# A change to a kernel

A Trainium2 kernel in raw Bass. Each change is traced through the code before it is run; then its result is given, and at the end why.

## The inputs

From the reference program:

~~~python
D_MODEL = 2048
BATCH = 1
SEQ = 256
DEPTH = 1
ATT_HEAD_DIM = 128
ATT_HEADS = D_MODEL // ATT_HEAD_DIM
ATT_KV_HEADS = ATT_HEADS // 4
ATT_GROUP = ATT_HEADS // ATT_KV_HEADS
WINDOW = 128
BLOCK = 128
ROPE_THETA = 10000.0
RWKV_HEAD_DIM = 64
RWKV_HEADS = D_MODEL // RWKV_HEAD_DIM
RWKV_DIM = RWKV_HEADS * RWKV_HEAD_DIM
DECAY_LORA = max(32, int(round(1.8 * D_MODEL ** 0.5 / 32)) * 32)
ICLR_LORA = max(32, int(round(1.8 * D_MODEL ** 0.5 / 32)) * 32)
GATE_LORA = max(32, int(round(0.6 * D_MODEL ** 0.8 / 32)) * 32)
D_FF = 4 * D_MODEL
NORM_EPS = 1e-6
GN_EPS = 64e-5
MASK_VALUE = -1e30
Q_COLS = ATT_HEADS * ATT_HEAD_DIM
KV_COLS = ATT_KV_HEADS * ATT_HEAD_DIM
SHIFT_SIZES = [RWKV_DIM, RWKV_DIM, RWKV_DIM, DECAY_LORA, DECAY_LORA, ICLR_LORA, ICLR_LORA, GATE_LORA]
SHIFT_COLS = sum(SHIFT_SIZES)
IN_SIZES = [Q_COLS, KV_COLS, KV_COLS, SHIFT_COLS, D_MODEL, D_MODEL]
IN_COLS = sum(IN_SIZES)
kernel_name = 'hybrid_swa_rwkv7_sandwich_block'
def setup_inputs(seed: int = 0) -> dict:
    key = jax.random.key(seed)
    ks = jax.random.split(key, 26)
    f32 = jnp.float32
    nrm = lambda k, shape, scale: scale * jax.random.normal(k, shape, f32)
    gain = lambda k: 1.0 + 0.05 * jax.random.normal(k, (DEPTH, D_MODEL), f32)
    return {
        'x': jax.random.normal(ks[0], (BATCH, SEQ, D_MODEL), f32),
        'norm_pre_mix': gain(ks[1]),
        'w_in': nrm(ks[2], (DEPTH, D_MODEL, IN_COLS), D_MODEL ** -0.5),
        'mu_shift': jax.random.uniform(ks[3], (DEPTH, SHIFT_COLS), f32),
        'attn_sink': nrm(ks[4], (DEPTH, ATT_HEADS), 0.5),
        'w0_fwd': jax.random.uniform(ks[5], (DEPTH, RWKV_DIM), f32, -4.0, 0.5),
        'w_up_fwd': nrm(ks[6], (DEPTH, DECAY_LORA, RWKV_DIM), 0.1),
        'w0_bwd': jax.random.uniform(ks[7], (DEPTH, RWKV_DIM), f32, -4.0, 0.5),
        'w_up_bwd': nrm(ks[8], (DEPTH, DECAY_LORA, RWKV_DIM), 0.1),
        'a0_fwd': nrm(ks[9], (DEPTH, RWKV_DIM), 0.1),
        'a_up_fwd': nrm(ks[10], (DEPTH, ICLR_LORA, RWKV_DIM), 0.1),
        'a0_bwd': nrm(ks[11], (DEPTH, RWKV_DIM), 0.1),
        'a_up_bwd': nrm(ks[12], (DEPTH, ICLR_LORA, RWKV_DIM), 0.1),
        'g_up': nrm(ks[13], (DEPTH, GATE_LORA, RWKV_DIM), GATE_LORA ** -0.5),
        'k_k': 0.85 + nrm(ks[14], (DEPTH, RWKV_DIM), 0.05),
        'k_a': 1.0 + nrm(ks[15], (DEPTH, RWKV_DIM), 0.05),
        'r_k': nrm(ks[16], (DEPTH, RWKV_DIM), 0.1),
        'ln_x_gain': gain(ks[17]),
        'ln_x_bias': nrm(ks[18], (DEPTH, RWKV_DIM), 0.01),
        'w_out': nrm(ks[19], (DEPTH, D_MODEL, D_MODEL), D_MODEL ** -0.5),
        'norm_post_mix': gain(ks[20]),
        'norm_pre_ffn': gain(ks[21]),
        'w_ffn_up': nrm(ks[22], (DEPTH, D_MODEL, D_FF), D_MODEL ** -0.5),
        'w_ffn_down': nrm(ks[23], (DEPTH, D_FF, D_MODEL), D_FF ** -0.5),
        'norm_post_ffn': gain(ks[24]),
    }
def setup_inputs(seed=0):
    import zlib
    import numpy as np
    out = dict(_drawn_inputs(seed))
    spreads = {}
    factors = {'attn_sink': 8.0, 'a0_fwd': 2.713, 'a0_bwd': 2.847, 'k_k': 3.049, 'ln_x_bias': 8.0}
    for name, (base, spread) in spreads.items():
        noise = np.random.default_rng([zlib.crc32(name.encode()), seed]).standard_normal(out[name].shape)
        drawn = base * np.exp(spread * noise) if base else spread * noise
        out[name] = __import__('jax').numpy.asarray(drawn.astype(out[name].dtype))
    for name, factor in factors.items():
        out[name] = (out[name] * factor).astype(out[name].dtype)
    return out
~~~

## The kernel

This version passes the check below. Parts that the changes do not touch are left out, as marked.

~~~python
from contextlib import ExitStack
import numpy as np
import concourse.bass as bass
from concourse import mybir
D = 2048
T = 256
P = 128
KT = D // P
HD = 128
KVH = 4
GRP = 4
PAIRS = D // P
# ... lines 13 to 19 left out
LV = 7
Q0, K0, V0 = 0, D, D + 512
# ... lines 22 to 32 left out
class Sig:
    def __init__(self, sem, per=1, base=0):
        self.sem, self.per, self.base = sem, per, base
    def n(self, count):
        return self.base + count
    def at(self, i, k=None):
        return self.base + self.per * i + (self.per if k is None else k)
    def before(self, i):
        return self.base + self.per * i
# ... lines 42 to 73 left out
def block_kernel(nc, I, cst_d, csa_d, lm_d, out_d):
    f32, f32r, i32 = mybir.dt.float32, mybir.dt.float32r, mybir.dt.int32
    ACT, ALU, AX = mybir.ActivationFunctionType, mybir.AluOpType, mybir.AxisListType
    w_in, w_out, w_up, w_dn = I["w_in"][0], I["w_out"][0], I["w_ffn_up"][0], I["w_ffn_down"][0]
    ctx = ExitStack()
    with ctx:
        nbuf = [0]
        def sb(name, shape, dt=f32, stack=ctx):
            return stack.enter_context(nc.sbuf_tensor(name, shape, dt))
        def sig(name, per=1):
            return Sig(ctx.enter_context(nc.semaphore(name)), per)
        raw = sb("raw", [P, 4, 2048])
        whi = sb("whi", [P, 2, 2048], f32r)
        wlo = sb("wlo", [P, 2, 2048], f32r)
        xT = sb("xT", [P, KT, 2, T], f32r)
        cst = sb("cst", [P, C_END])
        lmk = sb("lmk", [P, 2, LV, P], mybir.dt.float16)
        pA = sb("pA", [P, 112])
        pB = sb("pB", [P, 112])
# ... lines 93 to 98 stand in the diff
        mixers = ExitStack()
        mrg = sb("mrg", [P, KT, T], stack=mixers)
        lact = sb("lact", [P, 4, T], stack=mixers)
        gact = sb("gact", [P, 2, T], stack=mixers)
        muL = sb("muL", [P, 6], stack=mixers)
        raw4 = sb("raw4", [P, 4, T + 2], stack=mixers)
# ... lines 105 to 111 stand in the diff
        kr = sb("kr", [P, T], stack=att)
        qr = sb("qr", [P, 2, T], stack=att)
        vf = sb("vf", [P, T], stack=att)
        vtok = sb("vtok", [P, 2, HD], stack=att)
        scm = sb("scm", [P, 2, T], stack=att)
        prb = sb("prb", [P, 2, 2, T], stack=att)
# ... lines 118 to 163 left out
        ffn = ExitStack()
        hres = sb("hres", [P, 2, D], stack=ffn)
        acc = sb("acc", [P, 2, D], stack=ffn)
        gain = sb("gain", [P, D], stack=ffn)
# ... lines 168 to 181 stand in the diff
            ga_m=4, lo_nb=1, lo_df=1, lo_sh=1, lo_act=1, lo_fin=1, drv=1, zr=1,
            up_ld=1, sh_nb=1, sh_df=1, shifted=1, gate_t=1, sqd=1, ss=1, ssm=1, rs=1, rrep=1, rbc=1, nkk=1, gg=2,
            kAB=1, rkd=1, lw=1, la=1, lg=1, tws=1, decs=2, tas=1, gups=1, scan=2, inv=2, ar=2, tt=2, bhs=2, km1=2, km2=2,
            khs=2, kbs=1, t2=1, vtp=1, vts=1, gram=8, gmask=8, dt0=2, d0p=2, d0=2, ctm=12, wmm=12, wev=12,
# ... lines 186 to 193 stand in the diff
            "k_r1", "q_r1", "k_r", "q_r", "v_tp", "sc", "sc_m", "esink", "p_tp", "p_T", "o_ev", "ga_m", "lg", "y5", "due", "dum",
            "ye", "rese", "y1", "ym", "y3", "sme", "asc", "kbtp", "gate_t", "shifted", "up_sq", "up_re", "dn", "dn_acc", "o_cp")]
        for x in CHARGED:
            x.base = 1
        U_ATT, U_GA, U_LO, U_RW = 0, 24, 40, 46
        U_OUT = U_RW + 4 * PAIRS
        U_FF = U_OUT + 16
        FCH = 8
# ... lines 202 to 207 left out
        def _(sp):
            def load(u_static, u_count, src, n=P, style="B"):
                slot = u_static % 4
                first_gates = isinstance(u_count, int) and u_count < U_GA + 4
                sp.wait_ge(w_lo.sem, w_lo.n(u_count - (2 if first_gates else 3)))
                if style == "B":
                    dst = raw[:, slot, :].rearrange("p (k c) -> p k c", k=KT)[:, :, 0:n]
                else:
                    dst = raw[:, slot, :].rearrange("p (k c) -> p k c", k=4)
                sp.dma_start(dst, src).then_inc(raw_full[slot].sem, 16)
            def cols(c, n=P):
# ... lines 219 to 232 stand in the diff
            n_prm = 0
            for slot, names in ((0, PARAMS_A), (1, PARAMS_B)):
                row = 0
                for name in names:
                    v = mu[0:3 * D] if name == "mu_shift" else I[name][0]
                    n = v.shape[0] // P
                    sp.dma_start(prow[row:row + n, slot, :], v.rearrange("(t c) -> t c", c=P)).then_inc(s["ld_p"].sem, 16)
                    n_prm += 1
                    row += n
# ... lines 242 to 247 stand in the diff
                sp.dma_start(raw[:, slot, :].rearrange("p (k c) -> p k c", k=KT), cols(c)).then_inc(raw_full[slot].sem, 16)
            with sp.Fori(0, KVH - 1, 1) as i:
# ... lines 250 to 266 left out
            def pair_ups(i):
                if not isinstance(i, int) or i > 0:
                    sp.wait_ge(s["lg"].sem, s["lg"].before(i))
                for j, name in enumerate(("w_up_fwd", "w_up_bwd", "a_up_fwd", "a_up_bwd")):
                    sp.dma_start(upw[0:DL, j, :], I[name][0][:, bass.ds(P * i, P)]).then_inc(s["up_ld"].sem, 16)
                sp.dma_start(upg[:], I["g_up"][0][:, bass.ds(P * i, P)].rearrange("(k p) c -> p k c", p=P)).then_inc(s["up_ld"].sem, 16)
            pair_units(0)
            sp.wait_ge(s["ga_m"].sem, s["ga_m"].n(16))
            sp.wait_ge(s["o_ev"].sem, s["o_ev"].n(16))
# ... lines 276 to 281 left out
            def out_units(i, u0, wt, rows):
                for j in range(8):
                    nblk, kc = j // 4, j % 4
                    load(u0 + j, 8 * i + u0 + j, wt[kc * 512:(kc + 1) * 512, bass.ds(512 * nblk + 1024 * i, 512)]
                         .rearrange("(k p) c -> p k c", p=P), style="A")
            with sp.Fori(0, 2, 1) as i:
                out_units(i, U_OUT, w_out, D)
            sp.wait_ge(s["mg_lo"].sem, s["mg_lo"].n(16))
            sp.dma_start(hres[:], I["x"][0].rearrange("(b p) c -> p b c", p=P)).then_inc(s["ld_h"].sem, 16)
            sp.dma_start(gain[:], I["norm_post_mix"].partition_broadcast(P)[:, 0, :]).then_inc(s["ld_g"].sem, 16)
            with sp.Fori(0, FCH, 1) as i:
                for j in range(8):
                    load(U_FF + j, 16 * i + U_FF + j, w_up[:, bass.ds(P * j + 1024 * i, P)].rearrange("(k p) c -> p k c", p=P))
                for j in range(8):
# ... lines 296 to 302 stand in the diff
                sp.dma_start(out_d[0][b * P:(b + 1) * P, :], acc[:, b, :]).then_inc(s["done"].sem, 16)
            sp.wait_ge(s["done"].sem, s["done"].n(32))
        @block.scalar
        def _(act):
            A = nc.scalar
            def cut_hi(u_static, u, half=None):
                if half == 1:
                    A.activation(whi[:, u_static % 2, 1024:], raw[:, u_static % 4, 1024:], ACT.Copy).then_inc(w_hi.sem, 1)
                    return
                slot = u_static % 4
                step = u - u_static
                act.wait_ge(raw_full[slot].sem, raw_full[slot].n(raw_count(u_static) + step * 4))
                if u_static >= 2:
                    act.wait_ge(w_used.sem, w_used.n(u - 1))
                if half is None:
# ... lines 318 to 332 stand in the diff
                if u_static >= 2:
                    act.wait_ge(w_used.sem, w_used.n(u_static + 6 * i - 1))
                A.activation(whi[:, u_static % 2, :], raw[:, slot, :], ACT.Copy).then_inc(w_hi.sem, 1)
            def evacuate(j, g, u_static, u):
                act.wait_ge(w_used.sem, w_used.n(u + 1))
                bank = PB[u_static % 2]
                if j == 1:
                    act.wait_ge(s["v_tp"].sem, s["v_tp"].before(g))
                    A.activation(vf[:], bank[:, 0:T], ACT.Copy).then_inc(d_evac.sem, 1)
                    return
                if j == 0:
                    act.wait_ge(s["q_r1"].sem, s["q_r1"].before(g))
# ... lines 345 to 349 left out
                A.activation(tokA[64:P, 1, :], bank[0:64, 0:T], ACT.Copy).then_inc(d_evac.sem, 1)
            def gate_tanh(j, i):
                u = U_GA + j
                act.wait_ge(w_used.sem, w_used.n(4 * i + u + 1))
                act.wait_ge(s["ga_m"].sem, s["ga_m"].at(i, j))
                A.activation(tokA[:, j % 2, :], PB[u % 2][:, 0:T], ACT.Tanh, scale=0.5).then_inc(d_evac.sem, 1)
            def turned(g, h):
# ... lines 357 to 362 left out
            def exponentials(g, h):
                act.wait_ge(s["neg"].sem, s["neg"].at(g, h + 1))
                act.wait_ge(s["p_tp"].sem, s["p_tp"].at(g, h - 1) if h >= 2 else s["p_tp"].before(g))
                for qb in range(2):
                    x = A.activation(prb[:, h % 2, qb, :], scm[:, qb, :], ACT.Exp, bias=sm[:, 6 + qb:7 + qb],
                                     scale=float(HD) ** -0.5, accum_out=sm[:, 8 + qb:9 + qb])
                x.then_inc(s["ex"].sem, 1)
                A.activation(sm[:, 10:12], sm[:, 4:6], ACT.Exp).then_inc(s["esink"].sem, 1)
            def step(j, g, hg, u_static, i=0):
# ... lines 372 to 382 left out
                if j == 2 and g is not None:
                    act.wait_ge(s["v_tp"].sem, s["v_tp"].at(g))
                    A.activation(vtok[:].rearrange("p a b -> p (a b)"), PB[2][:, 0:T], ACT.Copy).then_inc(s["v_tok"].sem, 1)
                cut_attention(u_static + 2, i)
                h = (j + 3) % 6
                if hg is not None and h < 4:
# ... lines 389 to 394 stand in the diff
                for j in (3, 4, 5):
                    step(j, i, i, j, i)
# ... lines 397 to 408 left out
            for j in range(6):
                u = U_LO + j
                n = DL if j < 4 else P
                act.wait_ge(w_used.sem, w_used.n(u + 1))
# ... lines 413 to 432 left out
            def cut_pair(j, i, half=None):
                if i is not None:
                    cut_hi(U_RW + j + 2, 4 * i + U_RW + j + 2, half)
# ... lines 436 to 455 left out
            def key_parts(n):
                A.activation(kA[:], sh[:, 1, :], ACT.Copy, scale=der[:, bass.ds(64 + n, 1)])
                A.activation(kB[:], sh[:, 1, :], ACT.Copy, scale=der[:, bass.ds(80 + n, 1)]).then_inc(s["kAB"].sem, 1)
                A.activation(rk[:], sh[:, 0, :], ACT.Copy, scale=pB[:, bass.ds(32 + n, 1)]).then_inc(s["rkd"].sem, 1)
            def values(n):
                act.wait_ge(s["ym"].sem, s["ym"].before(n))
                act.wait_ge(s["vtp"].sem, s["vtp"].at(n))
                A.activation(Vt[:].rearrange("p a b -> p (a b)"), PB[5][:, 0:T], ACT.Copy).then_inc(s["vts"].sem, 1)
            def pair(i, n, d1, d2):
                w = lambda name, k=None: act.wait_ge(s[name].sem, s[name].at(i, k))
                act.wait_ge(s["y5"].sem, s["y5"].before(i))
                w("lg")
                A.activation(gup[:], PB[4][:, 0:T], ACT.Copy).then_inc(s["gups"].sem, 1)
                A.activation(gt[:], raw4[:, 3, 1:T + 1], ACT.Tanh, scale=0.5).then_inc(s["gate_t"].sem, 1)
                for d in range(2):
                    w("d0p", d + 1)
                    A.activation(Dm[d][:].rearrange("p a b -> p (a b)"), PB[5 + d][:, :], ACT.Copy).then_inc(s["d0"].sem, 1)
                    cut_pair(1, d1, d)
                for l in range(1, LV):
                    for d in range(2):
                        w("wmm", 2 * (l - 1) + d + 1)
# ... lines 477 to 483 stand in the diff
                if d1 is not None:
                    dense(3, d1)
                for c in range(2):
                    w("rhsm", c + 1)
                    A.activation(rhs[:].rearrange("p a b -> p (a b)"), PB[4][:, 0:T], ACT.Copy).then_inc(s["rhsc"].sem, 1)
                    if c == 0 and n is not None:
                        decays(n)
                    w("um", c + 1)
                    A.activation(U[:, c, :, :].rearrange("p a b -> p (a b)"), PB[5][:, 0:T], ACT.Copy).then_inc(s["ue"].sem, 1)
# ... lines 493 to 505 stand in the diff
                            dense(0, d2)
                    else:
                        cut_pair(0, d2, 0)
                        cut_pair(0, d2, 1)
                act.wait_ge(s["y3"].sem, s["y3"].before(i))
                w("ym")
                A.activation(ysb[:], PB[2][:, 0:T], ACT.Copy).then_inc(s["ye"].sem, 1)
# ... lines 513 to 515 left out
                A.activation(ysq[:], yc[:], ACT.Square).then_inc(s["ysqs"].sem, 1)
# ... lines 517 to 519 left out
                A.activation(yc[:], yc[:], ACT.Identity, scale=pB[:, bass.ds(48 + i, 1)],
                             bias=pB[:, bass.ds(64 + i, 1)]).then_inc(s["y2"].sem, 1)
# ... lines 522 to 530 left out
            A.activation(Vt[:].rearrange("p a b -> p (a b)"), PB[5][:, 0:T], ACT.Copy).then_inc(s["vts"].sem, 1)
# ... lines 532 to 534 left out
            with act.Fori(0, PAIRS - 2, 1) as i:
                pair(i, i + 1, i + 1, i + 2)
            pair(PAIRS - 2, PAIRS - 1, PAIRS - 1, None)
            pair(PAIRS - 1, None, None, None)
            act.wait_ge(w_used.sem, w_used.n(U_OUT))
# ... lines 540 to 547 stand in the diff
                    if j % 4 == 3:
# ... lines 549 to 572 stand in the diff
                    if j < 8:
                        act.wait_ge(w_used.sem, w_used.n(16 * i + u + 1))
                        act.wait_ge(s["up_sq"].sem, s["up_sq"].at(i, j - 1) if j else s["up_sq"].before(i))
                        A.activation(fa[:, j % 2, :], PB[u % 2][:, 0:T], ACT.Relu).then_inc(s["up_re"].sem, 1)
                    if not (last and j >= 14):
                        cut_hi(u + 2, 16 * i + u + 2)
                    if j < 8:
                        act.wait_ge(s["up_sq"].sem, s["up_sq"].at(i, j + 1))
                        if j == 0:
                            act.wait_ge(s["dn"].sem, s["dn"].before(i))
                        A.activation(ft[:, j, 0, :], fs[:, j % 2, :], ACT.Copy).then_inc(s["up_hi"].sem, 1)
# ... lines 584 to 586 left out
            act.wait_ge(s["dn_acc"].sem, s["dn_acc"].n(4 * FCH))
            sumsq(acc, 3, 48)
        @block.vector
        def _(dve):
            V = nc.vector
            def cut_lo(u_static, u, half=None):
                if half != 1:
                    dve.wait_ge(w_hi.sem, w_hi.n(u + 1))
                part = {None: slice(0, 2048), 0: slice(0, 1024), 1: slice(1024, 2048)}[half]
                x = V.tensor_tensor(wlo[:, u_static % 2, part], raw[:, u_static % 4, part], whi[:, u_static % 2, part].bitcast(f32),
                                    ALU.subtract)
                if half != 0:
                    x.then_inc(w_lo.sem, 1)
            def rstd(col, norm, eps=EPS):
                dve.wait_ge(s["n_sq"].sem, s["n_sq"].at(norm))
                V.tensor_reduce(small[:, col + 8:col + 10], small[:, col:col + 8].rearrange("p (b q) -> p b q", b=2), AX.X, ALU.add)\
                    .then_inc(s["n_st"].sem, 1)
# ... lines 604 to 630 stand in the diff
                r1, r2 = (s["k_r1"], s["k_r"]) if j == 0 else (s["q_r1"], s["q_r"])
                m = 1 if j == 0 else j - 1
                dst = kr[:] if j == 0 else qr[:, j % 2, :]
                if j == 0:
                    dve.wait_ge(s["q_r"].sem, s["q_r"].before(g))
# ... lines 636 to 639 left out
                V.tensor_tensor(tokB[:, 1, :], tokA[:, 1, :], sin, ALU.mult).then_inc(r1.sem, 1)
                dve.wait_ge(r1.sem, r1.at(g, m))
                if j == 0:
                    dve.wait_ge(s["sc"].sem, s["sc"].before(g))
                elif j >= 4:
                    dve.wait_ge(s["sc"].sem, s["sc"].at(g, j - 3))
                V.tensor_tensor(dst, tokB[:, 0, :], tokB[:, 1, :], ALU.add).then_inc(r2.sem, 1)
            def gate_product(j, i):
# ... lines 648 to 650 left out
                V.scalar_tensor_tensor(m, tokA[:, j % 2, :], 1.0, m, ALU.add, ALU.mult).then_inc(s["ga_m"].sem, 1)
# ... lines 652 to 738 left out
            def cut_pair(j, i, half=None):
                if i is not None:
                    cut_lo(U_RW + j + 2, 4 * i + U_RW + j + 2, half)
# ... lines 742 to 744 left out
            class Prep:
# ... lines 746 to 755 left out
                def shift(self):
                    w, col = self.w, self.col
# ... lines 758 to 765 left out
                def norm(self):
# ... lines 767 to 772 left out
                def products(self, d):
                    w = self.w
                    w("decs", d + 1)
                    for tb in range(2):
                        src = dec[d][:, P * tb:P * tb + P]
                        if d == 0:
                            x = V.tensor_tensor_scan(Pd[0][:, tb, 1:P + 1], src, zero[:], P0SCALE, ALU.mult, ALU.add)
                        else:
                            x = V.tensor_tensor_scan(Pd[1][:, tb, 0:P][:, ::-1], src[:, ::-1], zero[:], P0SCALE, ALU.mult, ALU.add)
                    inc(x, "scan")
# ... lines 783 to 825 left out
            class Tail:
# ... lines 827 to 843 left out
                def scale(self):
# ... lines 845 to 862 left out
            def pair(i, n, d1, d2):
# ... lines 864 to 866 left out
                for l in range(1, LV):
# ... lines 868 to 870 left out
                    for d in range(2):
                        nn = 2 * (l - 1) + d + 1
                        if l < LV - 1:
                            w("ddm", nn)
                            inc(V.tensor_tensor(part(Dm[d], d), part(Dm[d], d).bitcast(f32), small_(PB[5 if d == 0 else 2]), ALU.add), "dup")
                        w("dtm", nn)
# ... lines 877 to 883 stand in the diff
                        nx.neighbours()
                    elif nx:
# ... lines 886 to 895 left out
                    u2 = U[:, c, :, :].rearrange("p a b -> p (a b)")
                    inc(V.tensor_tensor(u2, PB[5][:, T:2 * T], u2, ALU.add), "due")
# ... lines 898 to 913 stand in the diff
                            nx.modified()
# ... lines 915 to 917 left out
                if nx is None:
# ... lines 919 to 966 left out
            cut_pair(0, 1)
            with dve.Fori(0, PAIRS - 2, 1) as i:
# ... lines 969 to 971 left out
            dve.wait_ge(s["y5"].sem, s["y5"].n(16))
# ... lines 973 to 1002 stand in the diff
                for j in range(16):
                    u = U_FF + j
                    if not (last and j >= 14):
                        cut_lo(u + 2, 16 * i + u + 2)
                    if j < 8:
                        dve.wait_ge(s["up_re"].sem, s["up_re"].at(i, j + 1))
                        V.tensor_tensor(fs[:, j % 2, :], fa[:, j % 2, :], fa[:, j % 2, :], ALU.mult).then_inc(s["up_sq"].sem, 1)
                        dve.wait_ge(s["up_sq"].sem, s["up_sq"].at(i, j + 1))
                        dve.wait_ge(s["up_hi"].sem, s["up_hi"].at(i, j + 1))
                        V.tensor_tensor(ft[:, j, 1, :], fs[:, j % 2, :], ft[:, j, 0, :].bitcast(f32), ALU.subtract).then_inc(s["up_lo"].sem, 1)
                    elif j % 2 == 1:
                        n = (j - 9) // 2
                        dve.wait_ge(s["dn"].sem, s["dn"].at(i, n + 1))
                        for b in range(2):
                            x = V.tensor_tensor(acc[:, b, 512 * n:512 * n + 512], acc[:, b, 512 * n:512 * n + 512], PB[2 + 2 * (n % 3) + b][:, :], ALU.add)
                        x.then_inc(s["dn_acc"].sem, 1)
            with dve.Fori(0, FCH - 1, 1) as i:
# ... lines 1020 to 1025 stand in the diff
                dve.wait_ge(s["f_n"].sem, s["f_n"].n(b + 1))
                V.tensor_tensor(acc[:, b, :], hres[:, b, :], acc[:, b, :], ALU.add).then_inc(s["f_o"].sem, 1)
        @block.gpsimd
        def _(pool):
            Gp = nc.gpsimd
            def power(norm, col):
                pool.wait_ge(s["n_st"].sem, s["n_st"].at(norm))
# ... lines 1033 to 1039 stand in the diff
                w("ssm")
                Gp.tensor_tensor(st[:, 4:8], st[:, 0:4], epsh[:, 0:4], ALU.pow).then_inc(s["rs"].sem, 1)
                incl = (Pd[0][:, :, 1:P + 1], Pd[1][:, :, 0:P])
                excl = (Pd[0][:, :, 0:P], Pd[1][:, :, 1:P + 1])
                pool.wait_ge(s["asc"].sem, s["asc"].before(n))
# ... lines 1045 to 1052 left out
                Gp.tensor_tensor(nb[:, 1, :], km[0][:], km[1][:], ALU.add).then_inc(s["kbs"].sem, 1)
# ... lines 1054 to 1090 left out
        def _(pe):
            M = nc.tensor.matmul
            def unit_b(u_static, u, k0=0, k1=KT):
                if k0 == 0:
                    pe.wait_ge(w_lo.sem, w_lo.n(u + 1))
                bank = PB[u_static % 2]
                hi, lo = whi[:, u_static % 2, :], wlo[:, u_static % 2, :]
                for k in range(k0, k1):
                    h, l = hi[:, P * k:P * k + P], lo[:, P * k:P * k + P]
                    M(bank[:, 0:T], h, xT[:, k, 0, :], start=k == 0, stop=False)
                    M(bank[:, 0:T], h, xT[:, k, 1, :], start=False, stop=False)
                    x = M(bank[:, 0:T], l, xT[:, k, 0, :], start=False, stop=k == KT - 1)
                if k1 == KT:
                    x.then_inc(w_used.sem, 1)
            def unit_a(u_static, u, act_tiles, banks, first, last, done=None):
                pe.wait_ge(w_lo.sem, w_lo.n(u + 1))
                hi, lo = whi[:, u_static % 2, :], wlo[:, u_static % 2, :]
                for k in range(4):
                    t = act_tiles[k]
                    for b in range(2):
                        ah, al = t[:, 0, P * b:P * b + P], t[:, 1, P * b:P * b + P]
                        wh, wl = hi[:, 512 * k:512 * k + 512], lo[:, 512 * k:512 * k + 512]
                        f, e = first and k == 0, last and k == 3
                        M(banks[b][:, :], ah, wh, start=f, stop=False)
                        M(banks[b][:, :], ah, wl, start=False, stop=False)
# ... lines 1116 to 1138 stand in the diff
                pe.wait_ge(s["sc_m"].sem, s["sc_m"].at(g, h - 1) if h >= 2 else s["sc_m"].before(g))
                for qb in range(2):
                    x = M(PB[3 + h % 2][:, T * qb:T * qb + T], qr[:, h % 2, P * qb:P * qb + P], kr[:], start=True, stop=True)
                x.then_inc(s["sc"].sem, 1)
            def turn(g, h):
                pe.wait_ge(s["prn"].sem, s["prn"].at(g, h + 1))
                pe.wait_ge(s["p_T"].sem, s["p_T"].at(g, h) if h else s["p_T"].before(g))
# ... lines 1146 to 1149 left out
            def weigh(g, h):
                pe.wait_ge(s["p_T"].sem, s["p_T"].at(g, h + 1))
                pe.wait_ge(s["v_tok"].sem, s["v_tok"].at(g))
                pe.wait_ge(s["o_ev"].sem, s["o_ev"].at(g, h) if h else s["o_ev"].before(g))
# ... lines 1154 to 1156 left out
            def step(j, g, hg, u_static, i=0):
# ... lines 1158 to 1173 left out
                if hg is not None and h < 4:
                    scores(hg, h)
                unit_b(u_static, u, 8, KT)
# ... lines 1177 to 1183 stand in the diff
                    step(j, i, i, j, i)
                for j in (0, 1, 2):
# ... lines 1186 to 1467 left out
            pe.wait_ge(s["mg_lo"].sem, s["mg_lo"].n(16))
            with pe.Fori(0, 2, 1) as i:
                for j in range(8):
                    n, kc = j // 4, j % 4
                    if kc == 0:
                        pe.wait_ge(s["o_cp"].sem, s["o_cp"].n(2 * i))
                    x = unit_a(U_OUT + j, 8 * i + U_OUT + j, [xT[:, 4 * kc + k, :, :] for k in range(4)], PB[2 * n:2 * n + 2], kc == 0, kc == 3)
# ... lines 1475 to 1487 stand in the diff
                    pe.wait_ge(s["up_lo"].sem, s["up_lo"].at(i, 4 * kc + 4))
                    if kc == 0:
                        pe.wait_ge(s["dn_acc"].sem, s["dn_acc"].at(i, n - 2) if n >= 3 else s["dn_acc"].before(i))
                    x = unit_a(U_FF + 8 + j, 16 * i + U_FF + 8 + j, [ft[:, 4 * kc + k, :, :] for k in range(4)],
                               PB[2 + 2 * (n % 3):4 + 2 * (n % 3)], kc == 0, kc == 1)
# ... lines 1493 to 1498 stand in the diff
def kernel(**inputs):
    import numpy as _np
# ... lines 1501 to 1513 left out
~~~

## The check

Each version is built for the chip and then run in the instruction-level simulator with its race detector on. The run must end, and the outputs must be finite and agree with the reference within bounds. A version can fail by a data race, a semaphore race, a deadlock, NaN or inf, wrong values, a read of memory that it has not written, or a refusal by the build. The simulator fills memory that was never written with NaN and refuses most reads of bytes that still belong to an earlier tile.

## Change 1, to the kernel above

~~~diff
--- before.py
+++ after.py
@@ -93,6 +93,7 @@
         small = sb("small", [P, 64])
         cells = sb("cells", [P, 8])
         epsh = sb("epsh", [P, 4])
+        diag = sb("diag", [P, 2, P])
         ident = cst[:, C_ID:C_ID + P]
         ones_mean, ones_half, hsel = cst[:, C_MEAN:C_MEAN + P], cst[:, C_HALF:C_HALF + P], cst[:, C_SEL:C_SEL + 2]
         PB = [ctx.enter_context(nc.psum_tensor(f"bank{b}", [P, 512], f32)) for b in range(8)]
@@ -105,7 +106,6 @@
         att = ExitStack()
         xtok = sb("xtok", [P, 2, D], stack=att)
         csa = sb("csa", [P, CA_END], stack=att)
-        xf = sb("xf", [P, 2, T], stack=att)
         prow = sb("prow", [P, 3, P], stack=att)
         tokA = sb("tokA", [P, 2, T], stack=att)
         tokB = sb("tokB", [P, 2, T], stack=att)
@@ -168,14 +168,13 @@
         ft = sb("ft", [P, 8, 2, T], f32r, stack=ffn)
         fa = sb("fa", [P, 2, T], stack=ffn)
         fs = sb("fs", [P, 2, T], stack=ffn)
-        junk = sb("junk", [P, 512], stack=ffn)
-        hf = sb("hf", [P, 2, T], stack=ffn)
+        junk = sb("junk", [P, 8, 512], stack=ffn)
         ffn.close()
         raw_full = [sig(f"raw_full{s}") for s in range(4)]
         w_hi, w_lo, w_used, d_evac = sig("w_hi"), sig("w_lo"), sig("w_used"), sig("d_evac")
         s = {}
         for name, per in dict(
-            ld_x=1, ld_c=1, ld_p=1, n_sq=8, n_st=2, n_pow=1, x_n=1, x_tp=1, x_gain=1, x_hi=1, x_lo=1, prm_ms=1,
+            ld_x=1, ld_c=1, ld_c2=1, ld_p=1, n_sq=8, n_st=2, n_pow=1, x_n=2, x_tp=1, x_hi=1, x_lo=1, prm_ms=1,
             prm_tp=1, prm_ev=1, exp_ms=1,
             k_r1=1, k_r=1, v_tp=1, v_tok=1, q_r1=4, q_r=4, sc=4, sc_m=4, mx=4, mx2=4, neg=4,
             ex=4, esink=4, den=4, rden=4, prn=4, p_tp=4, p_T=4, pv=4, o_ev=4,
@@ -186,8 +185,8 @@
             ddm=10, dtm=12, dup=10, dtup=12, kbtp=1, kbs2=1, rhsm=2, rhsc=2, um=2, ue=2, resm=2, rese=2, dum=2, due=2,
             smm=1, sme=1, ym=1, ye=1, mean=1, ycs=1, ysqs=1, var=1, vars=1, vpow=1, vrep=1, vbc=1, bonm=1, bonv=1, asc=1, plc=1,
             y1=1, y2=1, y3=1, y4=1, y5=1,
-            mg_hi=1, mg_lo=1, om=1, o_cp=1, ld_h=1, ld_g=1, m_n=1, m_h=1,
-            h_n=1, h_tp=1, h_g=1, h_hi=1, h_lo=1, up_re=8, up_sq=8, up_hi=8, up_lo=8, dn=4, dn_acc=4, f_n=1, f_o=1, ld_g2=1, done=1, acc0=1,
+            mg_hi=1, mg_lo=1, om=1, o_cp=1, ld_h=1, ld_g=1, m_h=1,
+            h_n=2, h_tp=1, h_hi=1, h_lo=1, up_re=8, up_sq=8, up_hi=8, up_lo=8, dn=4, dn_acc=4, f_n=1, f_o=1, ld_g2=1, done=1, acc0=1,
         ).items():
             s[name] = sig(name, per)
         CHARGED = [w_lo, d_evac] + [s[n] for n in (
@@ -219,14 +218,9 @@
                 return w_in[:, bass.ds(c, n)].rearrange("(k p) c -> p k c", p=P)
             for x in CHARGED:
                 sp.sem_inc(x.sem, 1)
-            sp.dma_start(xtok[:], I["x"][0].rearrange("(b p) c -> p b c", p=P)).then_inc(s["ld_x"].sem, 16)
-            for j in range(3):
-                c = (K0, V0, Q0)[j]
-                sp.dma_start(raw[:, j, :].rearrange("p (k c) -> p k c", k=KT), w_in[:, c:c + P].rearrange("(k p) c -> p k c", p=P))\
-                    .then_inc(raw_full[j].sem, 16)
+            for b in range(2):
+                sp.dma_start(xtok[:, b, :], I["x"][0][P * b:P * b + P, :]).then_inc(s["ld_x"].sem, 16)
             sp.dma_start(cst[:], cst_d).then_inc(s["ld_c"].sem, 16)
-            sp.dma_start(csa[:], csa_d).then_inc(s["ld_c"].sem, 16)
-            sp.dma_start(lmk[:], lm_d).then_inc(s["ld_c"].sem, 16)
             row = 0
             sp.wait_ge(s["prm_ms"].sem, s["prm_ms"].n(1))
             mu = I["mu_shift"][0]
@@ -242,6 +236,12 @@
             sp.dma_start(prow[0:4, 2, 0:DL], mu[3 * D:3 * D + 4 * DL].rearrange("(t c) -> t c", c=DL)).then_inc(s["ld_p"].sem, 16)
             sp.dma_start(prow[4:6, 2, :], mu[3 * D + 4 * DL:].rearrange("(t c) -> t c", c=P)).then_inc(s["ld_p"].sem, 16)
             sp.dma_start(sinkb[:], I["attn_sink"].partition_broadcast(P)[:, 0, :]).then_inc(s["ld_p"].sem, 16)
+            for j in range(3):
+                c = (K0, V0, Q0)[j]
+                sp.dma_start(raw[:, j, :].rearrange("p (k c) -> p k c", k=KT), w_in[:, c:c + P].rearrange("(k p) c -> p k c", p=P))\
+                    .then_inc(raw_full[j].sem, 16)
+            sp.dma_start(csa[:], csa_d).then_inc(s["ld_c2"].sem, 16)
+            sp.dma_start(lmk[:], lm_d).then_inc(s["ld_c2"].sem, 16)
             def attention_load(j, g, u, slot):
                 c = (K0 + P * g, V0 + P * g)[j] if j < 2 else Q0 + P * (j - 2) + 4 * P * g
                 sp.wait_ge(w_lo.sem, w_lo.n(u - 2))
@@ -296,7 +296,7 @@
                     nblk, kc = j // 2, j % 2
                     load(U_FF + 8 + j, 16 * i + U_FF + 8 + j,
                          w_dn[bass.ds(512 * kc + 1024 * i, 512), 512 * nblk:512 * nblk + 512].rearrange("(k p) c -> p k c", p=P), style="A")
-            sp.wait_ge(s["m_h"].sem, s["m_h"].n(2))
+            sp.wait_ge(s["m_h"].sem, s["m_h"].n(4))
             sp.dma_start(gain[:], I["norm_post_ffn"].partition_broadcast(P)[:, 0, :]).then_inc(s["ld_g2"].sem, 16)
             for b in range(2):
                 sp.wait_ge(s["f_o"].sem, s["f_o"].n(b + 1))
@@ -318,15 +318,18 @@
                     A.activation(whi[:, u_static % 2, :], raw[:, slot, :], ACT.Copy).then_inc(w_hi.sem, 1)
                 else:
                     A.activation(whi[:, u_static % 2, 0:1024], raw[:, slot, 0:1024], ACT.Copy)
-            act.wait_ge(s["ld_x"].sem, s["ld_x"].n(16))
+            squares_out = mrg[:].rearrange("p k t -> p (k t)")
+            act.wait_ge(s["ld_x"].sem, s["ld_x"].n(32))
             for b in range(2):
                 for q in range(4):
-                    A.activation(tokB[:].rearrange("p a t -> p (a t)"), xtok[:, b, 512 * q:512 * q + 512], ACT.Square,
-                                 accum_out=small[:, 4 * b + q:4 * b + q + 1]).then_inc(s["n_sq"].sem, 1)
-                    act.wait_ge(s["n_sq"].sem, s["n_sq"].n(4 * b + q + 1))
-            for k in range(KT):
-                act.wait_ge(s["x_gain"].sem, s["x_gain"].n(k + 1))
-                A.activation(xT[:, k, 0, :], xf[:, k % 2, :], ACT.Copy).then_inc(s["x_hi"].sem, 1)
+                    c = 4 * b + q
+                    A.activation(squares_out[:, 512 * c:512 * c + 512], xtok[:, b, 512 * q:512 * q + 512], ACT.Square,
+                                 accum_out=small[:, c:c + 1]).then_inc(s["n_sq"].sem, 1)
+            def hi_parts(turned, hi, banks, col):
+                for k in range(KT):
+                    act.wait_ge(s[turned].sem, k // 2 + 1)
+                    A.activation(xT[:, k, 0, :], banks[(k // 2) % 4][:, T * (k % 2):T * (k % 2) + T], ACT.Copy,
+                                 scale=pB[:, col + k:col + k + 1]).then_inc(s[hi].sem, 1)
             def cut_attention(u_static, i=0):
                 slot = u_static % 3 if u_static < U_GA else u_static % 4
                 act.wait_ge(raw_full[slot].sem, raw_full[slot].n(raw_count(u_static) + 32 * i))
@@ -389,6 +392,8 @@
                     exponentials(hg, h)
             cut_attention(0)
             cut_attention(1)
+            act.wait_ge(s["prm_ev"].sem, s["prm_ev"].n(3))
+            hi_parts("x_tp", "x_hi", PB[2:6], 80)
             for j in (0, 1, 2):
                 step(j, 0, None, j)
             with act.Fori(0, KVH - 1, 1) as i:
@@ -477,7 +482,7 @@
                         A.activation(W[d][:].rearrange("p a b -> p (a b)"), PB[4 - d][:, :], ACT.Copy).then_inc(s["wev"].sem, 1)
                         if l == 3 and d == 0 and d1 is not None:
                             dense(2, d1)
-                        if l in (3, 4) and d == 1 and d2 is not None:
+                        if l in (3, 4) and d == 1:
                             cut_pair(2, d1, l - 3)
                 w("kbtp")
                 A.activation(KB[:].rearrange("p a b -> p (a b)"), PB[3][:, :], ACT.Copy).then_inc(s["kbs2"].sem, 1)
@@ -493,13 +498,11 @@
                     if c == 0:
                         if n is not None:
                             decays_exp(n)
-                        if d2 is not None:
-                            cut_pair(3, d1, 0)
+                        cut_pair(3, d1, 0)
                         if n is not None:
                             rates(n)
                             squares(n)
-                        if d2 is not None:
-                            cut_pair(3, d1, 1)
+                        cut_pair(3, d1, 1)
                         if n is not None:
                             key_parts(n)
                         if d2 is not None:
@@ -540,8 +543,6 @@
             act.wait_ge(s["y5"].sem, s["y5"].n(16))
             for k in range(KT):
                 A.activation(xT[:, k, 0, :], mrg[:, k, :], ACT.Copy).then_inc(s["mg_hi"].sem, 1)
-            cut_hi(U_OUT, U_OUT)
-            cut_hi(U_OUT + 1, U_OUT + 1)
             with act.Fori(0, 2, 1) as i:
                 for j in range(8):
                     cut_hi(U_OUT + j + 2, 8 * i + U_OUT + j + 2)
@@ -549,24 +550,21 @@
                         n = j // 4
                         act.wait_ge(s["om"].sem, s["om"].n(2 * i + n + 1))
                         act.wait_ge(s["mg_lo"].sem, s["mg_lo"].n(16))
+                        act.wait_ge(s["n_sq"].sem, s["n_sq"].n(8 + 4 * i))
                         for b in range(2):
-                            x = A.activation(acc[:, b, bass.ds(512 * n + 1024 * i, 512)], PB[2 * n + b][:, :], ACT.Copy)
-                        x.then_inc(s["o_cp"].sem, 1)
+                            A.activation(junk[:, 2 * n + b, :], PB[2 * n + b][:, :], ACT.Square,
+                                         accum_out=small[:, bass.ds(16 + 4 * b + n + 2 * i, 1)]).then_inc(s["n_sq"].sem, 1)
             def sumsq(src, norm, col):
+                act.wait_ge(s["n_sq"].sem, s["n_sq"].before(norm))
                 for b in range(2):
                     for q in range(4):
-                        A.activation(junk[:], src[:, b, 512 * q:512 * q + 512], ACT.Square,
+                        if norm == 2 and q % 2 == 0:
+                            act.wait_ge(s["m_h"].sem, s["m_h"].n(2 * b + q // 2 + 1))
+                        A.activation(junk[:, 4 * b + q, :], src[:, b, 512 * q:512 * q + 512], ACT.Square,
                                      accum_out=small[:, col + 4 * b + q:col + 4 * b + q + 1]).then_inc(s["n_sq"].sem, 1)
-                        act.wait_ge(s["n_sq"].sem, s["n_sq"].at(norm, 4 * b + q + 1))
-            act.wait_ge(s["o_cp"].sem, s["o_cp"].n(4))
-            sumsq(acc, 1, 16)
-            act.wait_ge(s["m_h"].sem, s["m_h"].n(2))
             sumsq(hres, 2, 32)
-            for k in range(KT):
-                act.wait_ge(s["h_g"].sem, s["h_g"].n(k + 1))
-                if k == 0:
-                    act.wait_ge(w_used.sem, w_used.n(U_FF))
-                A.activation(xT[:, k, 0, :], hf[:, k % 2, :], ACT.Copy).then_inc(s["h_hi"].sem, 1)
+            act.wait_ge(w_used.sem, w_used.n(U_FF))
+            hi_parts("h_tp", "h_hi", PB[4:8], 96)
             def chunk(i, last):
                 for j in range(16):
                     u = U_FF + j
@@ -604,27 +602,28 @@
                 dve.wait_ge(s["n_st"].sem, s["n_st"].at(norm, 1))
                 V.tensor_scalar(small[:, col + 10:col + 12], small[:, col + 8:col + 10], 1.0 / D, eps, ALU.mult, ALU.add)\
                     .then_inc(s["n_st"].sem, 1)
-                dve.wait_ge(s["n_pow"].sem, s["n_pow"].at(norm))
             V.memset(prow[:], 0.0).then_inc(s["prm_ms"].sem, 1)
             V.memset(epsh[:], -0.5).then_inc(s["exp_ms"].sem, 1)
             rstd(0, 0)
-            for b in range(2):
-                V.tensor_scalar(xtok[:, b, :], xtok[:, b, :], small[:, 12 + b:13 + b], None, ALU.mult).then_inc(s["x_n"].sem, 1)
             dve.wait_ge(s["prm_tp"].sem, s["prm_tp"].n(3))
             V.tensor_copy(pA[:], PB[7][:, 0:112]).then_inc(s["prm_ev"].sem, 1)
             V.tensor_copy(pB[:], PB[7][:, 128:240]).then_inc(s["prm_ev"].sem, 1)
             V.tensor_copy(muL[:], PB[7][:, 256:262]).then_inc(s["prm_ev"].sem, 1)
             dve.wait_ge(s["prm_ev"].sem, s["prm_ev"].n(3))
-            for k in range(KT):
-                dve.wait_ge(s["x_tp"].sem, s["x_tp"].n(k // 2 + 1))
-                if k >= 2:
-                    dve.wait_ge(s["x_lo"].sem, s["x_lo"].n(k - 1))
-                V.tensor_scalar(xf[:, k % 2, :], PB[(k // 2) % 2][:, T * (k % 2):T * (k % 2) + T], pB[:, 80 + k:81 + k], None,
-                                ALU.mult).then_inc(s["x_gain"].sem, 1)
-                dve.wait_ge(s["x_hi"].sem, s["x_hi"].n(k + 1))
-                V.tensor_tensor(xT[:, k, 1, :], xf[:, k % 2, :], xT[:, k, 0, :].bitcast(f32), ALU.subtract).then_inc(s["x_lo"].sem, 1)
+            def diagonals(norm, col, name):
+                dve.wait_ge(s["n_pow"].sem, s["n_pow"].at(norm))
+                for b in range(2):
+                    V.tensor_scalar(diag[:, b, :], ident, small[:, col + 12 + b:col + 13 + b], None, ALU.mult).then_inc(s[name].sem, 1)
+            def lo_parts(hi, lo, banks, col):
+                for k in range(KT):
+                    dve.wait_ge(s[hi].sem, k + 1)
+                    V.scalar_tensor_tensor(xT[:, k, 1, :], banks[(k // 2) % 4][:, T * (k % 2):T * (k % 2) + T], pB[:, col + k:col + k + 1],
+                                           xT[:, k, 0, :].bitcast(f32), ALU.mult, ALU.subtract).then_inc(s[lo].sem, 1)
+            diagonals(0, 0, "x_n")
             cut_lo(0, 0)
             cut_lo(1, 1)
+            lo_parts("x_hi", "x_lo", PB[2:6], 80)
+            dve.wait_ge(s["ld_c2"].sem, s["ld_c2"].n(32))
             cos, sin = csa[:, CA_COS:CA_COS + T], csa[:, CA_SIN:CA_SIN + T]
             wmask = csa[:, CA_MASK:CA_MASK + 2 * T]
             def rotate(j, g):
@@ -877,7 +876,7 @@
                         inc(V.tensor_tensor(part(DT[d], 1 - d), part(DT[d], 1 - d).bitcast(f32), small_(PB[6 if d == 0 else 7]), ALU.add), "dtup")
                         if l == 1 and d == 0:
                             cut_pair(1, d1, 1)
-                        if l in (4, 5) and d == 1 and d2 is not None:
+                        if l in (4, 5) and d == 1:
                             cut_pair(2, d1, l - 4)
                 for c in range(2):
                     if nx and c == 0:
@@ -898,16 +897,14 @@
                     if c == 0:
                         if nx:
                             nx.keys()
-                        if d2 is not None:
-                            cut_pair(3, d1, 0)
+                        cut_pair(3, d1, 0)
                         w("smm")
                         for d in range(2):
                             x = V.scalar_tensor_tensor(Sm[:, d, :], PB[6][:, P * d:P * d + P], pl[:, d:d + 1], cst[:, C_SM:C_SM + P], ALU.mult, ALU.mult)
                         inc(x, "sme")
                         if nx:
                             nx.norm()
-                        if d2 is not None:
-                            cut_pair(3, d1, 1)
+                        cut_pair(3, d1, 1)
                         if nx:
                             nx.products(0)
                             nx.products(1)
@@ -973,30 +970,29 @@
             for k in range(KT):
                 dve.wait_ge(s["mg_hi"].sem, s["mg_hi"].n(k + 1))
                 V.tensor_tensor(xT[:, k, 1, :], mrg[:, k, :], xT[:, k, 0, :].bitcast(f32), ALU.subtract).then_inc(s["mg_lo"].sem, 1)
-            cut_lo(U_OUT, U_OUT)
-            cut_lo(U_OUT + 1, U_OUT + 1)
+            dve.wait_ge(s["ld_g"].sem, s["ld_g"].n(16))
             with dve.Fori(0, 2, 1) as i:
                 for j in range(8):
                     cut_lo(U_OUT + j + 2, 8 * i + U_OUT + j + 2)
+                    if j % 4 == 3:
+                        n = j // 4
+                        dve.wait_ge(s["n_sq"].sem, s["n_sq"].n(8 + 4 * i + 2 * n + 2))
+                        chunk_cols = bass.ds(512 * n + 1024 * i, 512)
+                        for b in range(2):
+                            x = V.tensor_tensor(acc[:, b, chunk_cols], PB[2 * n + b][:, :], gain[:, chunk_cols], ALU.mult)
+                        x.then_inc(s["o_cp"].sem, 1)
             rstd(16, 1, 4 * EPS)
+            dve.wait_ge(s["n_pow"].sem, s["n_pow"].at(1))
             dve.wait_ge(s["ld_h"].sem, s["ld_h"].n(16))
-            dve.wait_ge(s["ld_g"].sem, s["ld_g"].n(16))
+            dve.wait_ge(s["o_cp"].sem, s["o_cp"].n(4))
             for b in range(2):
-                V.scalar_tensor_tensor(acc[:, b, :], acc[:, b, :], small[:, 28 + b:29 + b], gain[:], ALU.mult, ALU.mult).then_inc(s["m_n"].sem, 1)
-                dve.wait_ge(s["m_n"].sem, s["m_n"].n(b + 1))
-                V.tensor_tensor(hres[:, b, :], hres[:, b, :], acc[:, b, :], ALU.add).then_inc(s["m_h"].sem, 1)
+                for half in range(2):
+                    hs = slice(1024 * half, 1024 * half + 1024)
+                    V.scalar_tensor_tensor(hres[:, b, hs], acc[:, b, hs], small[:, 28 + b:29 + b], hres[:, b, hs], ALU.mult, ALU.add)\
+                        .then_inc(s["m_h"].sem, 1)
             rstd(32, 2)
-            for b in range(2):
-                V.tensor_scalar(acc[:, b, :], hres[:, b, :], small[:, 44 + b:45 + b], None, ALU.mult).then_inc(s["h_n"].sem, 1)
-            for k in range(KT):
-                dve.wait_ge(s["h_tp"].sem, s["h_tp"].n(k // 2 + 1))
-                if k >= 2:
-                    dve.wait_ge(s["h_lo"].sem, s["h_lo"].n(k - 1))
-                V.tensor_scalar(hf[:, k % 2, :], PB[4 + (k // 2) % 2][:, T * (k % 2):T * (k % 2) + T], pB[:, 96 + k:97 + k], None,
-                                ALU.mult).then_inc(s["h_g"].sem, 1)
-                dve.wait_ge(s["h_hi"].sem, s["h_hi"].n(k + 1))
-                V.tensor_tensor(xT[:, k, 1, :], hf[:, k % 2, :], xT[:, k, 0, :].bitcast(f32), ALU.subtract).then_inc(s["h_lo"].sem, 1)
-            dve.wait_ge(s["h_tp"].sem, s["h_tp"].n(8))
+            diagonals(2, 32, "h_n")
+            lo_parts("h_hi", "h_lo", PB[4:8], 96)
             V.memset(acc[:], 0.0).then_inc(s["acc0"].sem, 1)
             dve.wait_ge(s["acc0"].sem, s["acc0"].n(1))
             def chunk(i, last):
@@ -1020,6 +1016,7 @@
                 chunk(i, False)
             chunk(FCH - 1, True)
             rstd(48, 3)
+            dve.wait_ge(s["n_pow"].sem, s["n_pow"].at(3))
             dve.wait_ge(s["ld_g2"].sem, s["ld_g2"].n(16))
             for b in range(2):
                 V.scalar_tensor_tensor(acc[:, b, :], acc[:, b, :], small[:, 60 + b:61 + b], gain[:], ALU.mult, ALU.mult).then_inc(s["f_n"].sem, 1)
@@ -1033,7 +1030,7 @@
                 Gp.tensor_tensor(small[:, col + 12:col + 14], small[:, col + 10:col + 12], epsh[:, 0:2], ALU.pow).then_inc(s["n_pow"].sem, 1)
             pool.wait_ge(s["exp_ms"].sem, s["exp_ms"].n(1))
             power(0, 0)
-            pool.wait_ge(s["ld_c"].sem, s["ld_c"].n(48))
+            pool.wait_ge(s["ld_c2"].sem, s["ld_c2"].n(32))
             blocks = lambda t: t.rearrange("p (a b) -> p a b", a=2)
             def prep(n):
                 w = lambda name, k=None: pool.wait_ge(s[name].sem, s[name].at(n, k))
@@ -1116,23 +1113,26 @@
                         x = M(banks[b][:, :], al, wh, start=False, stop=e)
                 x.then_inc(w_used.sem, 1)
                 return x
-            pe.wait_ge(s["ld_c"].sem, s["ld_c"].n(48))
+            pe.wait_ge(s["ld_c"].sem, s["ld_c"].n(16))
             pe.wait_ge(s["ld_p"].sem, s["ld_p"].n(16 * (len(PARAMS_A) + len(PARAMS_B) + 3)))
             for q in range(3):
                 nc.tensor.transpose(PB[7][:, P * q:P * q + P], prow[:, q, :], ident).then_inc(s["prm_tp"].sem, 1)
-            def token_tiles(src, banks, ready, free, done):
+            def token_tiles(src, banks, ready, free, done, u_static, u):
+                products = lambda k2: (pe.wait_ge(s[free].sem, 2 * k2 + 2), unit_b(u_static, u, 2 * k2, 2 * k2 + 2))
+                pe.wait_ge(s[ready].sem, 2)
                 for k2 in range(KT // 2):
-                    if k2 == 0:
-                        pe.wait_ge(s[ready].sem, 2)
-                    if k2 >= 2:
-                        pe.wait_ge(s[free].sem, 2 * (k2 - 1))
+                    if k2 >= 4:
+                        pe.wait_ge(s[free].sem, 2 * (k2 - 3))
                     for kk_ in range(2):
                         for b in range(2):
                             k = 2 * k2 + kk_
-                            x = nc.tensor.transpose(banks[k2 % 2][:, T * kk_ + P * b:T * kk_ + P * b + P], src[:, b, P * k:P * k + P], ident)
+                            x = M(banks[k2 % 4][:, T * kk_ + P * b:T * kk_ + P * b + P], src[:, b, P * k:P * k + P], diag[:, b, :],
+                                  start=True, stop=True)
                     x.then_inc(s[done].sem, 1)
-            token_tiles(xtok, PB[0:2], "x_n", "x_gain", "x_tp")
-            pe.wait_ge(s["x_lo"].sem, s["x_lo"].n(KT))
+                    if k2 >= 3:
+                        products(k2 - 3)
+                for k2 in range(5, 8):
+                    products(k2)
             def scores(g, h):
                 pe.wait_ge(s["k_r"].sem, s["k_r"].at(g))
                 pe.wait_ge(s["q_r"].sem, s["q_r"].at(g, h + 1))
@@ -1177,7 +1177,8 @@
                 h = (j + 2) % 6
                 if hg is not None and h < 4:
                     turn(hg, h)
-            for j in (0, 1, 2):
+            token_tiles(xtok, PB[2:6], "x_n", "x_lo", "x_tp", 0, 0)
+            for j in (1, 2):
                 step(j, 0, None, j)
             with pe.Fori(0, KVH - 1, 1) as i:
                 for j in (3, 4, 5):
@@ -1475,13 +1476,11 @@
                     if kc == 3:
                         pe.wait_ge(w_used.sem, w_used.n(8 * i + U_OUT + j + 1))
                         pe.sem_inc(s["om"].sem, 1)
-            token_tiles(acc, PB[4:6], "h_n", "h_g", "h_tp")
-            pe.wait_ge(s["h_lo"].sem, s["h_lo"].n(KT))
-            with pe.Fori(0, FCH, 1) as i:
-                for j in range(8):
+            pe.wait_ge(s["o_cp"].sem, s["o_cp"].n(4))
+            token_tiles(hres, PB[4:8], "h_n", "h_lo", "h_tp", U_FF, U_FF)
+            def ffn_chunk(i, first_unit):
+                for j in range(first_unit, 8):
                     pe.wait_ge(s["up_re"].sem, s["up_re"].at(i, j - 1) if j >= 2 else s["up_re"].before(i))
-                    if j < 2:
-                        pe.wait_ge(s["o_cp"].sem, s["o_cp"].n(4))
                     unit_b(U_FF + j, 16 * i + U_FF + j)
                 for j in range(8):
                     n, kc = j // 2, j % 2
@@ -1493,6 +1492,9 @@
                     if kc == 1:
                         pe.wait_ge(w_used.sem, w_used.n(16 * i + U_FF + 8 + j + 1))
                         pe.sem_inc(s["dn"].sem, 1)
+            ffn_chunk(0, 1)
+            with pe.Fori(0, FCH - 1, 1) as i:
+                ffn_chunk(i + 1, 0)
 INS = ["x", "norm_pre_mix", "w_in", "mu_shift", "attn_sink", "w0_fwd", "w_up_fwd", "w0_bwd", "w_up_bwd", "a0_fwd", "a_up_fwd",
        "a0_bwd", "a_up_bwd", "g_up", "k_k", "k_a", "r_k", "ln_x_gain", "ln_x_bias", "w_out", "norm_post_mix", "norm_pre_ffn",
        "w_ffn_up", "w_ffn_down", "norm_post_ffn"]
~~~

### Trace

1. The hunks in order.
 - New `diag` [P,2,P]; `xf`, `hf` removed; `junk` becomes [P,8,512].
 - Semaphores: `ld_c2` added, `x_n` and `h_n` per 2, `x_gain`, `m_n`, `h_g` dropped.
 - SP: x loaded in two DMAs; weight, `csa`, `lmk` loads moved later; gain reload waits `m_h` 4.
 - ACT: squares go to `mrg`; `hi_parts` reads PSUM banks 2-5 or 4-7; `cut_pair` guards lose `d2`; `U_OUT` cuts removed; output evacuation becomes squares into `junk`; `sumsq` only for norms 2 and 3.
 - DVE: `rstd` loses its `n_pow` wait; `diagonals`, `lo_parts`; `o_cp` comes from DVE; `hres` update fused.
 - Pool waits `ld_c2` 32. PE: `ld_c` 16, matmuls with `diag`, `unit_b` pieces interleaved, FFN chunk 0 peeled.

2. Space. `diag` adds 1024 B and lives throughout; `xf` returns 2048 B to the attention stack. The FFN stack grows by 7*2048 - 2048 = 12288 B, plus 1024. Printed FFN tiles: hres 16 KiB, acc 16, gain 8, ft 16, fa 2, fs 2, junk 16 = 76 KiB. Base: raw 32, whi 16, wlo 16, xT 32 = 96 KiB, plus cst, lmk (3.5 KiB) and small tiles. That is 76 + about 103 plus cst, below 208 unless cst is very large; the total cannot be formed exactly, but the mixers stack (mrg 16, lact 4, gact 2 and the rest) shares the region. Room exists.

3. Aliasing. `ffn` overlays `mixers` and `att`. Is `mrg` free when the first squares write it? `mrg` is a mixers tile, first used by the attention output; 2048 + 2048 columns = 4096 = KT*T, so c=0..7 fits. A later writer of `mrg` (attention output, gates) comes after x_tp, which follows n_sq through the norm chain. Ordered. NaN reads: none, since only written.

4. First norm. `ld_x` 32 = two DMAs of 16 on one semaphore; the full sum means both landed. `n_sq` counts 1..8, and `rstd(0,0)` waits `at(0)` = 8. ACT issues eight squares without waiting; they write disjoint ranges of `mrg` and distinct `small` columns. `n_st` 1, 2; pool power waits `n_st.at(0)` = 2, gives `n_pow` 1; `diagonals` waits `n_pow` 1, reads `ident` in cst. Does DVE have cst? PE waited `ld_c` 16 before the transposes, and DVE waits `prm_tp` 3, so cst has landed before DVE reads it transitively. `x_n` reaches 2.

5. PE in `token_tiles`: waits `x_n` 2, M(bank, xtok slice, diag): out[m,n] = sum_p xtok[p,m] diag[p,n] = scaled transpose. xtok is f32 and diag f32; same dtypes. xtok's DMA reaches PE through n_sq, n_st, n_pow, x_n. Good. Each bank holds four starts in disjoint 128 columns, each complete at once; a cleared has_written bit never matters because nothing adds, as the Trainium skill states for PSUM.

6. Banks 2-5 with k2%4. Tile k2=4 writes bank 2 after `x_lo` 2; ACT read of bank k=0,1 precedes `x_hi`, which precedes `x_lo`. k2=7 waits 8 and k2=3's... k2=7 frees bank 5 (k=6,7), `x_lo` 8. Good. Products k2-3=0 at k2=3 waits `x_lo` 2. Does DVE's lo come before cuts? `cut_lo(0)`, `cut_lo(1)` precede `lo_parts`; they need `w_hi` 1, 2 from ACT before `hi_parts`. ACT `cut_attention(0)` waits raw_full. SP loads raw without waiting on these. No cycle. `unit_b` with k0=0 waits `w_lo.n(1)` = base 1 + 1 = 2, correct.

7. Is ACT reading a bank while DVE reads the same bank? Question: `hi_parts` at k=1 reads bank 2 columns 256-511 while DVE's `lo_parts` at k=0 reads bank 2 columns 0-255. ACT's only wait in the loop is `s[turned] >= k//2+1`, which for k=1 is 1, already met. ACT issues k=1 right after k=0; DVE starts k=0 at `x_hi` 1. Both read bank 2, all quadrants, with nothing ordering them. The Trainium skill's PSUM page says any two engines on the same bank and quadrant collide, ScalarE-read with VectorE-read included. Does the check treat read/read as a conflict? The check names a race detector; whether it flags two reads is not shown. The prior code offers a test: the old chain had only DVE reading banks, writing `xf`, and ACT reading `xf`.

8. Passing-code comparison in the printed lines. The new output block does order it: DVE waits `n_sq` 8+4i+2n+2 before reading banks 2n, 2n+1, which ACT squared. That ordering keeps ACT and DVE off one bank, so the author guarded there; the wait could also exist for `junk`, but DVE reads no `junk`, so its only purpose is bank exclusion. In `hi_parts`/`lo_parts` no such guard exists. Also PE writes bank 2+k2%4 only after `x_lo`; PE against ACT is a different bank: k2=1 to bank 3 while ACT reads bank 2. Clean.

9. Timing of the overlap. ACT k=1 takes about 172+256 cycles at 1.2 GHz from when k=0 ends; DVE k=0 starts at `x_hi` 1 and runs about (120+256)/0.96 ns. They run together whenever PE has turned bank 2 and DVE has finished `cut_lo(1)`. At k=1 DVE may lag behind in cuts, but ACT's next stop is `x_tp` 2 and onward, and DVE k=2 waits `x_hi` 3 while ACT proceeds to k=3 in the same bank. So the overlap occurs on most trips.

10. Remaining places. Output: `n_sq` after norm 0 is 8. i=0, n=0: two squares give 10; DVE waits 8+0+0+2 = 10. n=1: 12; i=1: 8+4+2 = 14, 16. ACT waits `n_sq` >= 8+4i, 12 at i=1, its own prior count; this orders `junk` reuse. PE waits `o_cp` 2i at kc=0; DVE gives `o_cp` 1 per n, 2 per trip. `small` columns 16+4b+n+2i: 16..23. `rstd(16,1)` waits `n_sq.at(1)` = 16. Norm 2 sumsq waits `before(2)` = 16, then `m_h` 1..4; `junk` slots 0-3 rewritten after `n_sq` 16. Norm 3 waits 24, then `at(3)` 32.

11. `U_OUT` cuts. Previously `cut_pair` for i=15 was guarded by `d2`; now pair(14) with d1=15, d2=None runs `cut_pair(2,15)` and `(3,15)`: units U_RW+60+4 = U_OUT, and U_OUT+1. SP loads these units in order as left-out lines permit; `w_used` wait u-1 is U_OUT-1, in the dense of pair 15 done in `dense(2,d1)` and earlier. For j=2: cut waits unit U_RW+4*15+2-... u-1 = U_OUT-1 means units up to U_OUT-2 used, i.e. dense(2... wait index: 60+2-1 = unit j=1 of pair 15, done before. This matches the pattern of middle trips.

12. FFN. `token_tiles(hres, PB[4:8])` after `o_cp` 4; `h_n` 2 needs DVE `diagonals(2)`. hi_parts waits `w_used` U_FF before overwriting xT. `up_re` chunk 0 unit 0: `before(0)` = base 1... unit_b in PB[0], freed by `o_cp` 4. Peeled chunk starts at j=1, whose `before(0)` is immediate. `cut_hi` of U_FF, U_FF+1 comes from the out loop's j+2. acc memset follows lo_parts; acc was read by the `hres` updates on DVE, earlier and covered via m_h, n_sq. `lo_parts` 4:8 repeats the ACT/DVE bank sharing of step 7.

13. Weighing. Space and buffer reuse close. The riskiest access is ACT reading bank 2 columns 256-511 at k=1 while DVE reads bank 2 columns 0-255, with no wait either way; the Trainium skill names that pair a hardware collision, reads included. The check's description counts a PSUM bank conflict as a data race. The forecast is that conflict, with doubt left over whether the detector charges two reads.

Verdict before the run: it fails with a data race (chance of passing: 42 in 100).

### Result

The version failed with a data race.

~~~text
PsumBankConflict: PSUM bank conflict (core 0): DVE READ(bank2) and the earlier Activation READ(bank2) both use PSUM bank 2, partitions 0-31, and nothing orders them: the earlier instruction is Activation instruction #12 and engine DVE is only synchronized with Activation instructions through #11.
Prior Instruction I-566 : ACT Activation wait:S[x_tp]>=1 out=[dt.float32r@xT_set+512:[[8192, 128], [1, 256]]] in=[dt.float32@bank2_set+256:[[512, 128], [1, 256]], 0, dt.float32@pB_set+81:[[112, 128], [1, 1]], 0] func=ActivationFunctionType.Copy  update:S[x_hi]++1
Current Instruction I-1836 : DVE TensorScalarPtr wait:S[x_hi]>=1 out=[dt.float32r@xT_set+256:[[8192, 128], [1, 256]]] in=[dt.float32@bank2_set:[[512, 128], [1, 256]], dt.float32@pB_set+80:[[112, 128], [1, 1]], dt.float32@xT_set:[[8192, 128], [1, 256]]] op0=AluOpType.mult reverse0=False op1=AluOpType.subtract reverse1=False apply_transpose=False is_tensor_scalar_addr=False is_scalar_tensor_tensor=True is_tensor_tensor_scan=False negate_second_output=False  update:S[x_lo]++1
~~~

## Why change 1 failed

Another version passed the same check. Against the failing version (the hunks that bear on the fault; 3 others are left out):

~~~diff
--- before.py
+++ after.py
@@ -616,7 +616,8 @@
                     V.tensor_scalar(diag[:, b, :], ident, small[:, col + 12 + b:col + 13 + b], None, ALU.mult).then_inc(s[name].sem, 1)
             def lo_parts(hi, lo, banks, col):
                 for k in range(KT):
-                    dve.wait_ge(s[hi].sem, k + 1)
+                    if k % 2 == 0:
+                        dve.wait_ge(s[hi].sem, k + 2)
                     V.scalar_tensor_tensor(xT[:, k, 1, :], banks[(k // 2) % 4][:, T * (k % 2):T * (k % 2) + T], pB[:, col + k:col + k + 1],
                                            xT[:, k, 0, :].bitcast(f32), ALU.mult, ALU.subtract).then_inc(s[lo].sem, 1)
             diagonals(0, 0, "x_n")
~~~

In `hi_parts` ACT's only wait is `k // 2 + 1` on `x_tp`, so k=0 and k=1 both start at 1. Both read bank 2, columns 0-255 and then 256-511. The failing `lo_parts` waits `k + 1` on `x_hi`, so at k=0 DVE reads bank 2 columns 0-255 once ACT's k=0 read is done. ACT's k=1 read is then unordered. The message names this pair: I-566 reads `bank2_set+256` as ACT instruction #12, while I-1836 waits `S[x_hi]>=1` and is synchronized only through #11. Disjoint columns do not help. The Trainium skill's PSUM page counts by bank and 32-partition quadrant.

The repair waits `k + 2` at even k, so both ACT reads of a bank finish before DVE's first read of it. ACT returns to bank 2 at k=8 after `x_tp` 5, which PE raises after `x_lo` 2. This is a cure. Before the change only DVE read the transposed tiles in PSUM (banks 0-1, and 4-5 for the FFN), and ACT read `xf` or `hf`. The page measured ScalarE-read with VectorE-read raising the collision and returning wrong data, so a chip would be harmed whenever the reads overlap. Not run on a chip.

The trace in hindsight. Step 7 decided it, naming the exact pair; the message settles its open doubt that two reads count as a conflict. Step 8, "PE writes bank 2+k2%4 only after `x_lo`", is false: the wait stands under `if k2 >= 4`, so the first four tiles have none. Step 11, "unit j=1 of pair 15", is false: units through U_OUT-2 = U_RW+60+2 are needed, which is j=2. Step 13, "The check's description counts a PSUM bank conflict as a data race", is false: that description does not mention PSUM banks, and only the result classes the conflict so. Step 9's overlap times are an estimate, not run. Step 11's loads and step 2's full total rest on left-out lines. The second sharing in step 12, banks 4-7, is cured in the passing version by the same `lo_parts` wait.

To carry over. When a change has ScalarE and VectorE both read one PSUM bank, check that the wait covers every access by the other engine to that bank, not just the half being consumed.
